# A change to a kernel

A Trainium2 kernel in Tile. Each change is traced through the code before it is run; then its result is given, and at the end why.

## The inputs

From the reference program:

~~~python
D_MODEL = 1024
BATCH = 1
SEQ = 512
DEPTH = 2
DEC_BATCH = 8
DEC_SEQ = 8
PAST_LEN = 2048
PAGE_SIZE = 128
N_META = 16
MIX_WIDTH = D_MODEL
SB_HEADS = 8
SB_WIDTH = MIX_WIDTH // 2
SB_HEAD_DIM = SB_WIDTH // SB_HEADS
SB_BIAS_INIT = -6.0
Q_BLOCK = 128
POOL_WINDOWS = (2, 4, 8, 16)
POOL_GROUPS = len(POOL_WINDOWS)
POOL_WIDTH = MIX_WIDTH // 2
POOL_GROUP_DIM = POOL_WIDTH // POOL_GROUPS
POOL_CTX = max(POOL_WINDOWS) - 1
LRU_WIDTH = D_MODEL
LRU_BLOCKS = 8
LRU_BLOCK_DIM = LRU_WIDTH // LRU_BLOCKS
LRU_CONV = 4
LRU_C = 8.0
FFN_DIM = 2816
FFN_CONV = 3
LN_EPS = 1e-5
DN_ALPHA = (2.0 * DEPTH) ** 0.25
DN_BETA = (8.0 * DEPTH) ** -0.25
N_SB_LAYERS = (DEPTH + 1) // 2
N_LRU_LAYERS = DEPTH // 2
kernel_name = 'hybrid_stickbreak_pool_rglru_convffn_step'
~~~

The reference program's inputs, by name, type and shape:

~~~text
x_prompt: float32 [1, 512, 1024]
x_sample: float32 [8, 8, 1024]
cache_sb_k: float32 [1, 160, 128, 8, 64]
cache_sb_v: float32 [1, 160, 128, 8, 64]
page_table: int32 [8, 16]
state_pool: float32 [1, 8, 15, 512]
state_lru_conv: float32 [1, 8, 3, 1024]
state_lru_h: float32 [1, 8, 1024]
state_ffn_conv: float32 [2, 8, 2, 2816]
meta_tokens: float32 [16, 1024]
sb_w_in: float32 [1, 1024, 2048]
sb_logit_bias: float32 [1, 8]
sb_w_out: float32 [1, 1024, 1024]
pool_w: float32 [1, 4, 128, 128]
pool_scale: float32 [1, 512]
lru_w_in: float32 [1, 1024, 2048]
lru_conv_w: float32 [1, 4, 1024]
lru_conv_b: float32 [1, 1024]
lru_w_a: float32 [1, 8, 128, 128]
lru_b_a: float32 [1, 1024]
lru_w_x: float32 [1, 8, 128, 128]
lru_b_x: float32 [1, 1024]
lru_lambda: float32 [1, 1024]
lru_w_out: float32 [1, 1024, 1024]
ffn_w_up: float32 [2, 1024, 5632]
ffn_conv_w: float32 [2, 3, 2816]
ffn_conv_b: float32 [2, 2816]
ffn_w_down: float32 [2, 2816, 1024]
ln_g: float32 [2, 2, 1024]
ln_b: float32 [2, 2, 1024]
~~~

## The kernel

This version passes the check below. Parts that the changes do not touch are left out, as marked.

~~~python
from contextlib import ExitStack, nullcontext
from collections import deque
from functools import partial
from itertools import chain
import concourse.bass as bass
import concourse.tile as tile
from concourse import mybir
from concourse._compat import with_exitstack
F32 = mybir.dt.float32
F32R = mybir.dt.float32r
BF16 = mybir.dt.bfloat16
I32 = mybir.dt.int32
AF = mybir.ActivationFunctionType
OP = mybir.AluOpType
PSUM = bass.MemoryType.PSUM
D = 1024
KB = 8
NMETA, SEQ = 16, 512
TP = NMETA + SEQ
NS, TS = 8, 8
T = TP + NS * TS
HEADS, HD = 8, 64
PAGE, NPAGES = 128, 16
FFN = 2816
FB = FFN // 128
LGROUPS = ((0, 3), (3, 8))
GROUPS = ((0, 8), (8, 16), (16, 22))
CW = 296
CH = ((0, CW), (CW, T))
SKIP = 14
CH2 = ((SKIP, CW), (CW, T))
ALPHA = 4.0 ** 0.25
EPS = 1e-5
NEG = -1e30
ORDER = ('w0 r0 r1 r2 r3 p0 g0 p1 B01 g1 r4 p2 r5 p3 E01 B23 g2 g3 w1 p4 r6 p5 E23 B45 r7 g4 p6 g5 p7 E45 B67 g6 g7 E67 '
         'o0 o1 o2 o3 o4 o5 o6 o7')
NR = 2
HPS, HPN, HP = 400, 200, 10
KEPT = 3
LAG = 2
STEP = 3.5
HQ, EP = 19, 14
PRO = 6
JOINT = 4
WINDOWS = (2, 4, 8, 16)
CTX = 15
BW = 3 + TP + NS * 11
XW = TP + NS * (1 + TS)
CX = ((0, XW // 2), (XW // 2, XW))
_SM = {}
# ... lines 51 to 55 left out
NSM = _n
_CN = {}
# ... lines 58 to 61 left out
NCN = _n
@with_exitstack
def trunk(ctx: ExitStack, tc: tile.TileContext, I, O):
    nc = tc.nc
    pe, act, dve, pool, sp = nc.tensor, nc.scalar, nc.vector, nc.gpsimd, nc.sync
    con = ctx.enter_context(tc.tile_pool(name="con", bufs=1))
    wp = ctx.enter_context(tc.tile_pool(name="wp", bufs=3))
    xo = ctx.enter_context(tc.tile_pool(name="xo", bufs=8))
    hq = ctx.enter_context(tc.tile_pool(name="hq", bufs=HQ))
    lp = ctx.enter_context(tc.tile_pool(name="lp", bufs=1))
    sm = con.tile([128, NSM], F32, name="sm")
    ident = con.tile([128, 128], F32, name="ident")
    pti = con.tile([1, NS * NPAGES], I32, name="pti")
    nhb = con.tile([128, 10], F32, name="nhb")
    def smc(k, i):
        a = _SM[k][0] + i
        return sm[:, a:a + 1]
    def smr(k):
        return sm[:, _SM[k][0]:_SM[k][1]]
    zero = con.tile([128, 1], F32, name="zero")
    dve.memset(zero, 0.0)
    junk = con.tile([128, 1], F32, name="junk")
    ones = con.tile([128, 128], F32, name="ones")
    dve.memset(ones, 1.0 / D)
    def split(h, l, src, le=None):
        act.activation(h, src, AF.Copy)
        (le or dve).tensor_tensor(l, src, h.bitcast(F32), op=OP.subtract)
    wcfg = {"n": 0, "pools": [(wp, "whl")], "dma": sp}
    def weights(src, nk, le=None, parts=1, between=None):
        raw = wp.tile([128, 1024], F32, tag="wraw", name="wraw", bufs=2)
        wpool, tag = wcfg["pools"][wcfg["n"] % len(wcfg["pools"])]
        wcfg["n"] += 1
        w = wpool.tile([128, 2, 1024], F32R, tag=tag, name="whl")
        step = nk * 128 // parts
        for i in range(parts):
            if len(src.shape) == 3:
                wcfg["dma"].dma_start(raw[:, :nk * 128].rearrange("p (b n) -> p b n", b=src.shape[1]), src)
            else:
                wcfg["dma"].dma_start(raw[:, i * step:i * step + step], src[:, i * step:i * step + step])
        for i in range(parts):
            c = slice(i * step, i * step + step)
            split(w[:, 0, c], w[:, 1, c], raw[:, c], le)
            if between is not None:
                between(i)
        return w
    def mm3(ps, w, xh, xl, lo, hi, nk, k0=0, k1=None):
        n = 3 * k0
        k1 = nk if k1 is None else k1
        for wi, x in ((0, xh), (1, xh), (0, xl)):
            for k in range(k0, k1):
                s = slice(k * 128, (k + 1) * 128)
                pe.matmul(ps, lhsT=w[:, wi, s], rhs=x[k][:, lo:hi],
                          start=(n == 0), stop=(n == 3 * nk - 1))
                n += 1
    def blk(name, dt=F32):
        return hq.tile([128, T], dt, tag="q", name=name)
    def pairA(pfx, i, n=T):
        return (xo.tile([128, XW], F32R, tag="xh", name=f"{pfx}h{i}")[:, :n],
                xo.tile([128, XW], F32R, tag="xl", name=f"{pfx}l{i}")[:, :n])
    def tilesA(pfx):
        t = [pairA(pfx, i) for i in range(KB)]
        return [a for a, _ in t], [b for _, b in t]
    def tilesB(pfx):
        return ([blk(f"{pfx}h{i}", F32R) for i in range(KB)], [blk(f"{pfx}l{i}", F32R) for i in range(KB)])
    rr = {0: [lp.tile([128, CW], F32, name=f"r0_{m}") for m in range(KB)]}
    psum, lpool = {}, {0: lp}
    class Residual:
        def __init__(self, wsrc, nk, ih, il, gain, ln, last=False, chunks=CH, keep=3):
            self.__dict__.update(wsrc=wsrc, nk=nk, ih=ih, il=il, gain=gain, ln=ln, last=last, chunks=chunks, keep=keep)
            self.w = {}
            self.pend = deque()
            self.c, self.rest, self.first, self.s, self.dev = {}, {}, {}, {}, {}
            self.xh = self.xl = None
        def x(self, ci, m):
            lo, hi = self.chunks[ci]
            return rr[ci][m][:, lo - CH[ci][0]:hi - CH[ci][0]]
        def lt(self, ci, tag):
            lo, hi = self.chunks[ci]
            tag += str(ci)
            return lpool[ci].tile([128, CH[ci][1] - CH[ci][0]], F32, tag=tag, name=tag, bufs=2 if tag[:2] == "sq" else 1)[:, :hi - lo]
        def ps(self, ci, name):
            lo, hi = self.chunks[ci]
            return psum["l"](name)[:, :hi - lo]
        def mms(self, ci):
# ... lines 146 to 148 left out
            for n, m in enumerate(range(KB) if ci == 0 else range(KB - 1, -1, -1)):
                w = self.w.pop(m, None)
                if w is None:
                    w = weights(self.wsrc[m], nk)
                if ci == 0 and m >= KB - self.keep:
                    self.w[m] = w
                p = psum["d"]("pr")[:, :hi - lo]
                mm3(p, w, self.ih, self.il, lo, hi, nk, 0, nk // 2)
                yield 0.19 * nk, 0.09 * nk
                mm3(p, w, self.ih, self.il, lo, hi, nk, nk // 2, nk)
                if prev is not None:
                    prev()
                prev = partial(self.post, ci, m, p, n)
                yield 0.19 * nk, 0.09 * nk
            self.finish(ci, prev)
        def both(self, nj):
# ... lines 165 to 167 left out
            seq += [(m, 1) for m in range(KB - 1, nj - 1, -1)]
            late = deque()
            for m, ci in seq:
                lo, hi = self.chunks[ci]
                if m not in ws:
                    ws[m] = weights(self.wsrc[m], nk)
                p = psum["d"]("pr")[:, :hi - lo]
                for k in (0, nk // 2):
                    mm3(p, ws[m], self.ih, self.il, lo, hi, nk, k, nk // 2 if k == 0 else nk)
                    if seen[0] == KB:
                        self.pop(late.popleft())
                if prev is not None:
                    prev()
                prev = partial(self.post, ci, m, p, seen[ci])
                seen[ci] += 1
                if ci:
                    del ws[m]
                if (m, ci) == (KB - 1, 0):
                    late.extend([1, 1, 2, 2] + [1] * (2 * (KB - nj) - 4))
# ... lines 187 to 189 left out
        def finish(self, ci, prev):
            self.pend.append(prev)
            self.pend.append(partial(self.stats, ci))
            for m in range(KB):
                self.pend.append(partial(self.urgent, HPN, self.norm, ci, m))
        def urgent(self, n, f, *args):
            with tc.high_priority(n):
                f(*args)
        def post(self, ci, m, p, n):
            x = self.x(ci, m)
            dve.scalar_tensor_tensor(x, x, self.gain, p, op0=OP.mult, op1=OP.add)
            if n == 0:
                self.c[ci] = [self.lt(ci, t) for t in ("S1", "S2")]
                self.rest[ci] = []
                q = self.ps(ci, "sh")
                pe.matmul(q, lhsT=ones, rhs=x, start=True, stop=True)
                self.s[ci] = q
                if "hold" not in psum:
                    self.s[ci] = self.lt(ci, "s")
                    act.activation(self.s[ci], q, AF.Copy)
            S1, S2 = self.c[ci]
            dve.scalar_tensor_tensor(x, self.s[ci], -float(KB), x, op0=OP.mult, op1=OP.add)
# ... lines 212 to 216 left out
            act.activation(sq, x, AF.Square)
            if self.last and ci == 1 and n >= KB - NR:
                self.rest[ci].append((x, sq))
            else:
                dve.tensor_tensor(S1, self.first.pop(ci, S1), x, op=OP.add)
                pool.tensor_tensor(S2, S2, sq, op=OP.add)
        def stats(self, ci):
            S1, S2 = self.c[ci]
            del self.s[ci]
            mu, q2 = self.ps(ci, "mu"), self.ps(ci, "q2")
            rest = self.rest[ci]
            for p, S, k in ((mu, S1, 0), (q2, S2, 1)):
                for i, r in enumerate([S] + [x[k] for x in rest]):
                    pe.matmul(p, lhsT=ones, rhs=r, start=i == 0, stop=i == len(rest))
            self.c[ci] = mu, q2
            self.urgent(HPS, self.deviation, ci, S1, S2)
        def deviation(self, ci, S1, S2):
            mu, q2 = self.c[ci]
            act.activation(S1, mu, AF.Square)
            act.activation(junk, mu[:, :1], AF.Abs_reciprocal_sqrt, scale=0.0, bias=ones[:, :1])
            self.dev[ci] = dve.scalar_tensor_tensor(S2, q2, EPS, S1, op0=OP.add, op1=OP.subtract)
            act.activation(S1, S2, AF.Abs_reciprocal_sqrt)
            t = self.lt(ci, "sq")
            dve.scalar_tensor_tensor(t, S1, -0.5, S1, op0=OP.mult, op1=OP.mult)
            dve.tensor_tensor(t, t, S2, op=OP.mult)
            dve.scalar_tensor_tensor(q2, t, 1.5, S1, op0=OP.add, op1=OP.mult)
            if not self.last and self.xh is None:
                self.xh, self.xl = tilesB("x")
        def norm(self, ci, m):
            lo, hi = self.chunks[ci]
            mu, rs = self.c[ci]
            x = self.x(ci, m)
            g, b = smc("lng", self.ln * 8 + m), smc("lnb", self.ln * 8 + m)
            with tc.issue_after(self.dev[ci].ins):
                dve.tensor_tensor(x, x, mu, op=OP.subtract)
            dve.scalar_tensor_tensor(x, x, g, rs, op0=OP.mult, op1=OP.mult)
            act.activation(x, x, AF.Identity, bias=b)
            if self.last:
                sp.dma_start(O["y"][:, m, lo - SKIP:hi - SKIP], x)
            else:
                h = self.xh[m][:, lo:hi]
                act.activation(h, x, AF.Copy)
                pool.tensor_tensor(self.xl[m][:, lo:hi], x, h.bitcast(F32), op=OP.subtract)
        def pop(self, n=1):
            for _ in range(n):
                if self.pend:
                    self.pend.popleft()()
        def second(self):
            for k, _ in enumerate(self.mms(1)):
                if k == 0:
                    self.pop()
                elif k >= 2:
                    self.pop(1 if k < 12 else 2)
    with ExitStack() as c1:
        kvp = c1.enter_context(tc.tile_pool(name="kvp", bufs=3))
        p1 = c1.enter_context(tc.tile_pool(name="p1", bufs=1))
        tp = c1.enter_context(tc.tile_pool(name="tp", bufs=7))
        ps = c1.enter_context(tc.tile_pool(name="ps1", bufs=1, space=PSUM))
        def pst(tag, name):
            return ps.tile([128, 512], F32, tag=tag, name=name, bufs={"d": 2, "z": 2, "t": 2}.get(tag, 1))
        psum["d"] = partial(pst, "d")
        psum["l"] = partial(pst, "z")
        def tmp(name, dt=F32, n=T):
            return hq.tile([128, n], dt, tag="q", name=name)
        def small(name):
            return tp.tile([128, 257], F32, tag="s", name=name)
        xh, xl = tilesA("x")
        def load_x():
            lo, hi = CH[0]
            for i in range(KB):
                sp.dma_start(rr[0][i], I["xT"][:, i, lo:hi])
                split(xh[i][:, lo:hi], xl[i][:, lo:hi], rr[0][i])
        raw = wp.tile([128, 1024], F32, tag="wraw", name="wraw", bufs=2)
        w0 = wp.tile([128, 2, 1024], F32R, tag="whl", name="whl")
        xr = []
        for i in range(KB):
            if i % 2 == 0:
                sp.dma_start(raw[:, i * 128:i * 128 + 256], I["w_qk"][0][:, i * 128:i * 128 + 256])
            xr.append(tmp(f"xr{i}", n=T - CW))
            sp.dma_start(xr[i], I["xT"][:, i, CH[1][0]:])
        for i in range(KB):
            if i % 2 == 0:
                c = slice(i * 128, i * 128 + 256)
                split(w0[:, 0, c], w0[:, 1, c], raw[:, c])
            split(xh[i][:, CH[1][0]:], xl[i][:, CH[1][0]:], xr[i])
        wqk = [w0, weights(I["w_qk"][1], KB)]
        load_x()
# ... lines 304 to 309 left out
        cn = p1.tile([128, 66], F32, name="cn")
        sp.dma_start(cn, I["const"][:, _CN["inv"][0]:])
        mk = tmp("mk")
        sp.dma_start(mk[:, :464], I["const"][:, 128:592])
        mb = p1.tile([128, 128 + 464], BF16, name="mb")
# ... lines 315 to 320 left out
        def qk(m, ch, w):
            lo, hi = CH[ch]
            p = pst("d", "pqk")[:, :hi - lo]
            for k in (0, 4):
                mm3(p, w, xh, xl, lo, hi, KB, k, k + 4)
                if k == 0:
                    yield 1.5, 0.73
            if m < 4:
                act.activation(qT[m][:, lo:hi], p, AF.Copy)
            else:
                act.activation(kT[m - 4][:, lo:hi], p, AF.Copy)
                if ch == 0:
                    sp.dma_start(O["kT"][:, m - 4, :], kT[m - 4])
            yield 1.5, 0.73
        order = [(0, 1)]
        for m in range(1, KB):
# ... lines 337 to 345 left out
        for b in range(2):
            t = p1.tile([128, 4, 4, 32], F32, name=f"qb{b}")
# ... lines 348 to 354 left out
        qt = p1.tile([128, 4, 32], F32, name="qt")
# ... lines 356 to 360 left out
        qz = [[p1.tile([128, 128], F32, name=f"qz{h2}_{i}") for i in range(2)] for h2 in range(2)]
        for h2 in range(2):
            for t in qz[h2]:
                pool.memset(t[64 - h2 * 64:128 - h2 * 64, :], 0.0)
        ots = p1.tile([128, 4, 80], F32, name="ots")
        st = {}
        def weigh(z, n, bias, nbias, carry, new):
            sg = new("sg")
            kp = new("kp")
            act.activation(sg[:, :n], z[:, :n], AF.Sigmoid, bias=bias, scale=0.125)
            act.activation(kp[:, :n], z[:, :n], AF.Sigmoid, bias=nbias, scale=-0.125)
            dve.tensor_tensor_scan(kp[:, n - 1::-1], kp[:, n - 1::-1], zero.to_broadcast([128, n]),
                                   1.0 if carry is None else carry, op0=OP.mult, op1=OP.add)
            if carry is None:
                dve.tensor_tensor(sg[:, :n - 1], sg[:, :n - 1], kp[:, 1:n], op=OP.mult)
            else:
                pool.tensor_copy(kp[:, n:n + 1], carry)
                dve.tensor_tensor(sg[:, :n], sg[:, :n], kp[:, 1:n + 1], op=OP.mult)
            return sg, kp[:, 0:1]
        def g_v():
            v.extend(hq.tile([128, 512], F32, tag="q", name=f"v{i}") for i in range(5))
            for half in range(2):
                w = [weights(I["w_v"][2 * half + i], KB) for i in range(2)]
                for i in range(5):
                    n = 128 if i < 4 else T - SEQ
                    p = pst("d", "pv")[:n, :256]
                    j = 0
                    for k in range(KB):
                        s = slice((k % 4) * 256, (k % 4 + 1) * 256)
                        for x, wi in ((xh, 0), (xl, 0), (xh, 1)):
                            pe.matmul(p, lhsT=x[k][:, i * 128:i * 128 + n], rhs=w[k // 4][:, wi, s],
                                      start=(j == 0), stop=(j == 3 * KB - 1))
                            j += 1
                    act.activation(v[i][:n, half * 256:(half + 1) * 256], p, AF.Copy)
                    if half == 1:
                        sp.dma_start(O["v"][i * 128:i * 128 + n, :], v[i][:n, :])
                    yield 2.6, 0.6
            st["v"] = True
        def g_qk():
            for m in range(KB - KEPT, KB):
                yield from qk(m, 0, wqk[m])
        def g_pool():
            pout = p1.tile([128, 4, 1 + NS, CTX], F32, name="pout")
            sp.dma_start(pout[:, :, 1:, :], I["st_pool"])
            dd = {}
            for g in (3, 2, 1, 0):
                w = weights(I["w_u"][g], KB)
                if g == 0:
                    wpl = weights(I["w_pool"], 4)
                W = WINDOWS[g]
                ue = [tmp(f"ue{g}"), small(f"us{g}")]
                nP = CTX + TP
                nS = NS * (CTX + TS)
                pool.memset(ue[0][:, :CTX], 0.0)
                us = ue[1][:, :nS].rearrange("p (s n) -> p s n", s=NS)
                pool.tensor_copy(us[:, :, :CTX], pout[:, g, 1:, :])
                for lo, hi in CH:
                    p = pst("d", "pu")[:, :hi - lo]
                    mm3(p, w, xh, xl, lo, hi, KB, 0, 4)
                    yield 1.5, 0.73
                    mm3(p, w, xh, xl, lo, hi, KB, 4, 8)
                    e = min(hi, TP)
                    act.activation(ue[0][:, CTX + lo:CTX + e], p[:, :e - lo], AF.Copy)
                    if hi > TP:
                        act.activation(us[:, :, CTX:], p[:, TP - lo:].rearrange("p (s n) -> p s n", s=NS), AF.Copy)
                    yield 1.5, 0.73
                pool.tensor_copy(pout[:, g, 0, :], ue[0][:, nP - CTX:nP])
                pool.tensor_copy(pout[:, g, 1:, :], us[:, :, TS:])
                d = ue[0]
                for part, n in ((0, nP), (1, nS)):
                    s = ue[part]
                    step = 1
                    while step < W:
                        s2 = (small if part else tmp)(f"s{g}_{part}_{step}")
                        dve.tensor_tensor(s2[:, step * 2 - 1:n], s[:, step * 2 - 1:n], s[:, step - 1:n - step],
                                          op=OP.add)
                        s = s2
                        step *= 2
                    if part == 0:
                        m = small(f"pm{g}")
                        dve.tensor_tensor(m[:, :16], s[:, CTX:CTX + 16], cn[:, g * 16:g * 16 + 16], op=OP.mult)
                        dve.tensor_tensor(m[:, :16], m[:, :16], ue[0][:, CTX:CTX + 16], op=OP.subtract)
                        dve.scalar_tensor_tensor(d[:, CTX:n], s[:, CTX:n], 1.0 / W, ue[0][:, CTX:n],
                                                 op0=OP.mult, op1=OP.subtract)
                        dve.tensor_copy(d[:, CTX:CTX + 16], m[:, :16])
                    else:
                        sv = s[:, :n].rearrange("p (s n) -> p s n", s=NS)[:, :, CTX:]
                        ds = p1.tile([128, NS * TS], F32, name=f"ds{g}")
                        dve.scalar_tensor_tensor(ds.rearrange("p (s n) -> p s n", s=NS), sv, 1.0 / W,
                                                 us[:, :, CTX:], op0=OP.mult, op1=OP.subtract)
                dd[g] = d, ds
            sp.dma_start(O["pool"], pout)
            oh, ol = st["o"] = tilesA("o")
            def parts(g):
                d, ds = dd[g]
                dh, dl = tmp(f"dh{g}", F32R), tmp(f"dl{g}", F32R)
                split(dh[:, :TP], dl[:, :TP], d[:, CTX:CTX + TP])
                split(dh[:, TP:], dl[:, TP:], ds)
                return g, dh, dl
            nxt = parts(3)
            for g in (2, 1, 0, None):
                g0, dh, dl = nxt
                if g is not None:
                    nxt = parts(g)
                yield 0.0
                for lo, hi in CH:
                    p = pst("d", "pp")[:, :hi - lo]
                    j = 0
                    for wi, x in ((0, dh), (0, dl), (1, dh)):
                        pe.matmul(p, lhsT=wpl[:, wi, g0 * 128:g0 * 128 + 128], rhs=x[:, lo:hi],
                                  start=(j == 0), stop=(j == 2))
                        j += 1
                    sc = smc("psc", g0)
                    act.activation(oh[4 + g0][:, lo:hi], p, AF.Copy, scale=sc)
                    dve.scalar_tensor_tensor(ol[4 + g0][:, lo:hi], p, sc, oh[4 + g0][:, lo:hi].bitcast(F32),
                                             op0=OP.mult, op1=OP.subtract)
                yield 0.8
        def g_prompt():
            oh, ol = st["o"]
            acc, zq, aq = {}, deque(), deque()
            def zs(c, i, h2):
                h, n = 2 * c + h2, 128 * (i + 1)
                rows = slice(h2 * 64, h2 * 64 + 64)
                q = qz[h2][i % 2]
                pool.tensor_copy(q[rows, :], qT[c][rows, i * 128:n])
                z = pst("z", "zp")
                pe.matmul(z[:, :n], lhsT=q, rhs=kT[c][:, :n], start=True, stop=False)
                pe.matmul(z[:, i * 128:n], lhsT=idb, rhs=cmb, start=False, stop=True)
                return weigh(z, n, smc("hb", h), nhb[:, h:h + 1], None, tmp)[0]
            def tr(c, i, h2, a):
                n = 128 * (i + 1)
                t = pst("t", "tpp")
                for k in range(i + 1):
                    pe.transpose(t[:, k * 128:k * 128 + 128], a[:, k * 128:k * 128 + 128], ident)
                A = p1.tile([128, 512], F32, tag="at", name=f"at{c}_{i}_{h2}", bufs=4)
                act.activation(A[:, :n], t[:, :n], AF.Copy)
                return A
            def av(c, i, at):
                if i == 0:
                    acc[c] = pst("op", "op")
                o, n = acc[c], 128 * (i + 1)
                for k in range(i + 1):
                    for h2 in range(2):
                        h = 2 * c + h2
                        pe.matmul(o[h2 * 64:h2 * 64 + 64, i * 128:n], lhsT=v[k][:, h * 64:h * 64 + 64],
                                  rhs=at[h2][:, k * 128:k * 128 + 128], start=(k == 0), stop=(k == i))
                if i == 3:
                    split(oh[c][:, :SEQ], ol[c][:, :SEQ], o)
            steps = [(c, i, h2) for c in range(4) for i in range(4) for h2 in range(2)]
            for s in steps + [None] * (LAG + 3):
                if s is not None:
                    zq.append((s, zs(*s)))
                    yield 0.25 * (s[1] + 1)
                if len(zq) > LAG or (s is None and zq):
                    (c, i, h2), a = zq.popleft()
                    aq.append(((c, i), tr(c, i, h2, a)))
                    yield 0.12 * (i + 1)
                if len(aq) > 2 or (s is None and len(aq) > 1):
                    at = [aq.popleft(), aq.popleft()]
                    av(*at[0][0], [x[1] for x in at])
                    yield 0.3 * (at[0][0][1] + 1)
        def g_tail():
            z = pst("z", "zt")
            z2 = pst("z", "zt2")
            for c in range(4):
                pe.matmul(z[c * 32:c * 32 + 32, :], lhsT=qt[:, c, :], rhs=kT[c][:, :512], start=True, stop=True)
            for c in range(4):
                pe.matmul(z2[c * 32:c * 32 + 32, :16], lhsT=qt[:, c, :], rhs=kT[c][:, 512:TP],
                          start=True, stop=False)
            pe.matmul(z2[:, :16], lhsT=idb, rhs=tmb, start=False, stop=True)
            tb, tnb = smc("hbr", 1), nhb[:, 9:10]
            a2, carry = weigh(z2, 16, tb, tnb, None, small)
            a1, _ = weigh(z, 512, tb, tnb, carry, tmp)
            yield 0.6
            t = pst("t", "tt")
            for k in range(4):
                pe.transpose(t[:, k * 128:k * 128 + 128], a1[:, k * 128:k * 128 + 128], ident)
            an1 = tmp("an1")
            act.activation(an1[:, :512], t, AF.Copy)
            t = pst("t", "tt")
            pe.transpose(t[:16, :128], a2[:, :16], ident)
            an2 = small("an2")
            act.activation(an2[:16, :128], t[:16, :128], AF.Copy)
            yield 1.5, 0.73
            o = pst("op", "op")
            for k in range(5):
                for c in range(4):
                    l = an1[:, k * 128 + c * 32:k * 128 + c * 32 + 32] if k < 4 else an2[:16, c * 32:c * 32 + 32]
                    vv = v[k] if k < 4 else v[4][:16]
                    pe.matmul(o[c * 32:c * 32 + 32, :128], lhsT=l, rhs=vv[:, c * 128:c * 128 + 128],
                              start=(k == 0), stop=(k == 4))
            ot = small("ot")
            act.activation(ot[:, :128], o[:, :128], AF.Copy)
            t = pst("t", "tt")
            pe.transpose(t[:, :128], ot[:, :128], ident)
            tv = t[:, :128].rearrange("p (c h q) -> p c h q", c=4, h=2)
            for h2 in range(2):
                rows = slice(h2 * 64, h2 * 64 + 64)
                dve.tensor_copy(ots[rows, :, :16], tv[rows, :, h2, :])
            yield 2.0
        def g_out():
            st["res"] = Residual(I["w_o"], KB, *st["o"], ALPHA, 0, keep=2)
            yield from st["res"].mms(0)
        def g_sample():
            hp = partial(tc.high_priority, HP)
            sb, snb = smc("hbr", 0), nhb[:, 8:9]
            last = NPAGES // 2 - 1
            units = [(r, u) for r in range(4) for u in [None] + list(range(last, -1, -1))]
            paged = [x for x in units if x[1] is not None]
            carry, acc, kts, vts, an0 = {}, {}, {}, {}, {}
            page = {}
            def load(src, tiles, n):
# ... lines 573 to 575 left out
                t = tiles[r, u] = kvp.tile([128, 2, 2, 512], F32, tag=src, name=src)
                for b in range(2):
                    for j in range(2):
                        g = (2 * r + b) * NPAGES + 2 * u + j
                        if g not in page:
                            page[g] = nc.values_load(
                                pti[0:1, g:g + 1], engines=(mybir.EngineType.SP,), min_val=0,
                                max_val=I["ck"].shape[0] - 1,
                                skip_runtime_bounds_check_because="page ids index the pool")
                        pg = page[g] if src == "ck" else page.pop(g)
                        sp.dma_start(t[:, b, j, :], I[src][bass.ds(pg, 1)].rearrange("o p n -> (o p) n"))
            def logits(r, u):
                z = pst("z", "zs")
                if u is None:
                    for b in range(2):
                        for c in range(4):
                            pe.matmul(z[c * 32:c * 32 + 32, :80], lhsT=qb[b][:, c, r, :], rhs=kT[c][:, SEQ:T],
                                      start=(b == 0), stop=False)
                    pe.matmul(z[:, :80], lhsT=idb, rhs=smb[:, r * 80:r * 80 + 80], start=False, stop=True)
                    return z, 80
                kt = kts.pop((r, u))
                for b in range(2):
                    for c in range(4):
                        pe.matmul(z[c * 32:c * 32 + 32, :256].rearrange("p (j n) -> p j n", j=2),
                                  lhsT=qb[b][:, c, r, :], rhs=kt[:, b, :, c * 128:c * 128 + 128],
                                  start=(b == 0), stop=(b == 1))
                return z, 256
            def soften(r, z, n):
                a, carry[r] = weigh(z, n, sb, snb, carry.get(r), small)
                return a
            def transp(r, u, a):
                t = pst("t", "ts")
                an = small("an0" if u is None else "an")
                if u is None:
                    an0[r] = an
                    pe.transpose(t[:80, :128], a[:, :80], ident)
                    act.activation(an[:80, :128], t[:80, :128], AF.Copy)
                else:
                    for j in range(2):
                        pe.transpose(t[:, j * 128:j * 128 + 128], a[:, j * 128:j * 128 + 128], ident)
                    act.activation(an[:, :256], t[:, :256], AF.Copy)
                return an
            def weighted(r, u, an):
                if u == last:
                    acc[r] = pst("os", "av").rearrange("p (b n) -> p b n", b=2)[:, :, :128]
                av, vt = acc[r], vts.pop((r, u))
                for j in range(2):
                    for c in range(4):
                        pe.matmul(av[c * 32:c * 32 + 32], lhsT=an[:, j * 128 + c * 32:j * 128 + c * 32 + 32],
                                  rhs=vt[:, :, j, c * 128:c * 128 + 128],
                                  start=(u == last and j == 0), stop=False, skip_group_check=True)
                if u == 0:
                    for c in range(4):
                        for b in range(2):
                            pe.matmul(av[c * 32:c * 32 + 32, b, :], lhsT=an0[r][:80, c * 32:c * 32 + 32],
                                      rhs=v[4][:80, c * 128:c * 128 + 128], start=False, stop=(b == 1),
                                      skip_group_check=True)
# ... lines 633 to 637 left out
            def finish(r, os_):
                t = pst("t", "ts")
                pe.transpose(t[:, :128], os_[:, 128:256], ident)
                tv = t[:, :128].rearrange("p (c b h q) -> p c b h q", c=4, b=2, h=2)
                for h2 in range(2):
                    rows = slice(h2 * 64, h2 * 64 + 64)
                    dve.tensor_copy(ots[rows, :, 16 + r * 16:32 + r * 16].rearrange("p c (b q) -> p c b q", b=2),
                                    tv[rows, :, :, h2, :])
            for n in range(2):
                load("ck", kts, n)
            load("cv", vts, 0)
            a, an, done = None, None, None
            nk, nv, clk = 2, 1, 0.0
            for k in range(-1, len(units) + 1):
                cur = units[k] if 0 <= k < len(units) else None
                nxt = units[k + 1] if k + 1 < len(units) else None
                prev = units[k - 1] if k >= 1 else None
                if prev is not None and prev[1] == 0:
                    while "v" not in st:
                        clk -= spend(next(fill))
                fin = None
                if nxt is not None:
                    if nxt[1] is not None:
                        load("ck", kts, nk)
                        load("cv", vts, nv)
                        nk, nv = nk + 1, nv + 1
                    with hp():
                        z = logits(*nxt)
                if prev is not None and prev[1] is not None:
                    with hp():
                        fin = weighted(*prev, an)
                with hp():
                    an_ = transp(*cur, a) if cur is not None else None
                    if nxt is not None:
                        a = soften(nxt[0], *z)
                    if done is not None:
                        finish(*done)
                an, done = an_, fin
                clk += STEP
                while clk > 0.0:
                    f = next(fill, None)
                    if f is None:
                        break
                    clk -= spend(f)
            finish(*done) if done is not None else None
        def spend(f):
            return f[0] if isinstance(f, tuple) else f
        fill = chain(g_qk(), g_v(), g_pool(), g_prompt(), g_tail(), g_out())
        with tc.manual_schedule(engines={mybir.EngineType.PE}):
            g_sample()
            for _ in fill:
                pass
        oh, ol = st["o"]
        for c in range(4):
            split(oh[c][:, SEQ:], ol[c][:, SEQ:], ots[:, c, :])
        res = st["res"]
    rp = ctx.enter_context(tc.tile_pool(name="rp", bufs=1))
    lpool[1] = rp
    ps = ctx.enter_context(tc.tile_pool(name="ps2", bufs=1, space=PSUM))
    w2 = ctx.enter_context(tc.tile_pool(name="w2", bufs=3))
    ep = ctx.enter_context(tc.tile_pool(name="ep", bufs=EP))
    wcfg.update(pools=[(wp, "whl"), (w2, "w2")], dma=sp)
    def pd(name, n=512):
        return ps.tile([128, 512], F32, tag="d", name=name, bufs=4)[:, :n]
    psum["d"] = pd
    psum["l"] = lambda name: ps.tile([128, 512], F32, tag="l", name=name, bufs=4)
    psum["hold"] = True
    def et(name, dt=F32, n=BW):
        return ep.tile([128, n], dt, tag="e", name=name)
    rr[1] = [rp.tile([128, T - CW], F32, name=f"r1_{m}") for m in range(KB)]
    for m in range(KB):
        sp.dma_start(rr[1][m], I["xT"][:, m, CH[1][0]:])
    def evac_ext(e, p, lo, hi, k):
        z = min(hi, TP)
        act.activation(e[:, k + lo:k + z], p[:, :z - lo], AF.Copy)
        if hi > TP:
            ev = e[:, k + TP:k + TP + NS * (k + TS)].rearrange("p (s n) -> p s n", s=NS)
            act.activation(ev[:, :, k:], p[:, TP - lo:].rearrange("p (s n) -> p s n", s=NS), AF.Copy)
    def ext_view(e, k):
        return e[:, k + TP:k + TP + NS * (k + TS)].rearrange("p (s n) -> p s n", s=NS)
    def ffn(L, res, last):
        xh, xl = res.xh, res.xl
        chunks = res.chunks
        skip = chunks[0][0]
        fst = rp.tile([128, FB, NS, 2], F32, tag="fst", name=f"fst{L}")
        sp.dma_start(fst, I["st_ffn"][L])
        fout = rp.tile([128, FB, 1 + NS, 2], F32, tag="fout", name=f"fout{L}")
        es, ts = {}, {}
        def g_chunk(j, w, ci):
            lo, hi = chunks[ci]
            p = pd("pg", hi - lo)
            mm3(p, w, xh, xl, lo, hi, KB, 0, 4)
            yield
            mm3(p, w, xh, xl, lo, hi, KB, 4, 8)
            if ci == 0:
                e = es[j] = et(f"ge{j}")
                pool.memset(e[:, :2 + skip], 0.0)
                pool.tensor_copy(ext_view(e, 2)[:, :, :2], fst[:, j])
            evac_ext(es[j], p, lo, hi, 2)
            yield
        def conv(j):
            e = es.pop(j)
            ev = ext_view(e, 2)
            pool.tensor_copy(fout[:, j, 0, :], e[:, TP:TP + 2])
# ... lines 742 to 745 left out
            t = ts[j] = et(f"gc{j}")
            dve.tensor_scalar(t[:, :n], e[:, :n], cws[0], smc("fcb", L * FB + j), op0=OP.mult, op1=OP.add)
            dve.scalar_tensor_tensor(t[:, :n], e[:, 1:n + 1], cws[1], t[:, :n], op0=OP.mult, op1=OP.add)
            dve.scalar_tensor_tensor(t[:, :n], e[:, 2:n + 2], cws[2], t[:, :n], op0=OP.mult, op1=OP.add)
            act.activation(t[:, :n], t[:, :n], AF.Gelu_apprx_tanh)
        def val(j):
            t = ts.pop(j)
            tv = t[:, 2 + TP:2 + TP + NS * (TS + 2)].rearrange("p (s n) -> p s n", s=NS)[:, :, :TS]
            wv = weights(I["w_vv"][L, j], KB)
# ... lines 755 to 763 left out
            h, l = pairA("f", j)
            split(h[:, skip:], l[:, skip:], f[:, skip:], pool)
            return h, l
        ws = {}
        n = 0
        for j in range(PRO):
            ws[j] = weights(I["w_g"][L, j], KB, pool)
            for _ in g_chunk(j, ws[j], 0):
                if n == 0:
                    res.pop()
                elif n >= 2:
                    res.pop(2)
                n += 1
        res.pop(99)
        for j in range(PRO):
            for _ in g_chunk(j, ws[j], 1):
                pass
            conv(j)
        for gi, (a, b) in enumerate(GROUPS):
# ... lines 783 to 793 left out
            if gi < len(GROUPS) - 1:
                for m in range(KB):
                    w = weights(I[f"w_d{gi}"][L, m], nk)
                    for ci, (lo, hi) in enumerate(chunks):
                        p = pd("pdn", hi - lo)
                        mm3(p, w, hh, hl, lo, hi, nk)
                        x = rr[ci][m][:, lo - CH[ci][0]:]
                        dve.scalar_tensor_tensor(x, x, ALPHA if gi == 0 else 1.0, p, op0=OP.mult, op1=OP.add)
            else:
# ... lines 803 to 808 left out
    lst = rp.tile([128, KB, NS, 3], F32, tag="fst", name="lst")
    sp.dma_start(lst, I["st_conv"])
    lco = rp.tile([128, KB, 1 + NS, 3], F32, name="lco")
    lho = rp.tile([128, KB, 1 + NS], F32, name="lho")
    lm = smr("lam")
    sc4 = con.tile([128, KB], F32, name="sc4")
    w1 = con.tile([128, 4, KB], F32, name="w1")
    dve.tensor_scalar(w1[:, 0], lm, -1.0, None, op0=OP.mult)
    dve.tensor_tensor(w1[:, 1], lm, w1[:, 0], op=OP.max)
    act.activation(w1[:, 1], w1[:, 1], AF.Sigmoid, scale=-1.0)
    dve.tensor_scalar(w1[:, 2], w1[:, 1], -1.0, 2.0, op0=OP.mult, op1=OP.add)
    dve.reciprocal(w1[:, 2], w1[:, 2])
# ... lines 821 to 830 left out
    sc8 = con.tile([128, KB], F32, name="sc8")
    dve.tensor_scalar(sc8, w1[:, 0], -16.0, None, op0=OP.mult)
    xh, xl = res.xh, res.xl
    es, gts, xcs, hss = {}, {}, {}, {}
    ys, wgas, rgs, igs = {}, {}, {}, {}
    def rec_c(i, w, ci):
        lo, hi = CH[ci]
        p = pd("prc", hi - lo)
        mm3(p, w, xh, xl, lo, hi, KB, 0, 4)
        yield
        mm3(p, w, xh, xl, lo, hi, KB, 4, 8)
        if ci == 0:
            e = es[i] = et(f"re{i}")
            pool.memset(e[:, :3], 0.0)
            pool.tensor_copy(ext_view(e, 3)[:, :, :3], lst[:, i])
        evac_ext(es[i], p, lo, hi, 3)
        yield
    def gate_c(i, w, ci):
        lo, hi = CH[ci]
        p = pd("pgt", hi - lo)
        mm3(p, w, xh, xl, lo, hi, KB, 0, 4)
        yield
        mm3(p, w, xh, xl, lo, hi, KB, 4, 8)
        if ci == 0:
            gts[i] = blk(f"gt{i}")
        act.activation(gts[i][:, lo:hi], p, AF.Copy)
        yield
    def conv4(i):
        e = es.pop(i)
        ev = ext_view(e, 3)
        pool.tensor_copy(lco[:, i, 0, :], e[:, TP:TP + 3])
        pool.tensor_copy(lco[:, i, 1:, :], ev[:, :, TS:])
        n = TP + NS * (TS + 3)
        cws = [smc("lcw", k * 8 + i) for k in range(4)]
        t = et(f"rt{i}")
        act.activation(t[:, :n], e[:, :n], AF.Identity, scale=cws[0], bias=smc("lcb", i))
        dve.scalar_tensor_tensor(t[:, :n], e[:, 1:n + 1], cws[1], t[:, :n], op0=OP.mult, op1=OP.add)
        dve.scalar_tensor_tensor(t[:, :n], e[:, 2:n + 2], cws[2], t[:, :n], op0=OP.mult, op1=OP.add)
# ... lines 869 to 874 left out
        dve.tensor_copy(ch, xc)
        pool.tensor_tensor(cl, xc, ch.bitcast(F32), op=OP.subtract)
        xcs[i] = xc, ch, cl
    def starts(t):
        return t[:, TP:XW].rearrange("p (s n) -> p s n", s=NS)[:, :, 0:1]
    def tokens(t):
        return t[:, TP:XW].rearrange("p (s n) -> p s n", s=NS)[:, :, 1:]
    order = {}
    def after(key):
        return tc.issue_after(order[key].ins) if key in order else nullcontext()
    def gates(i):
# ... lines 886 to 888 left out
        with after("sqrt"):
            for k, (dst, bn) in enumerate(((rgs[i], "lba"), (igs[i], "lbx"))):
                for lo, hi in CX:
                    p = psum["l"]("pga")[:, :hi - lo]
                    j = 0
                    for wi, x in ((0, ch), (1, ch), (0, cl)):
                        pe.matmul(p, lhsT=wga[:, wi, c0 + k * 128:c0 + k * 128 + 128], rhs=x[:, lo:hi],
                                  start=(j == 0), stop=(j == 2))
                        j += 1
                    order["sig"] = act.activation(dst[:, lo:hi], p, AF.Sigmoid, bias=smc(bn, i))
    def lru(ids):
        ws = {}
        with after("sig"), after("gelu"):
            for i in ids:
                w = ws[i] = et(f"aa{i}", n=XW)
                act.activation(w, rgs[i], AF.Exp, scale=sc8[:, i:i + 1])
            for i in ids:
                order["tanh"] = act.activation(rgs[i], rgs[i], AF.Tanh, scale=sc4[:, i:i + 1])
        for i in ids:
            w, rg, ig = ws[i], rgs.pop(i), igs.pop(i)
            xc = xcs.pop(i)[0]
            pool.tensor_tensor(ig, ig, xc, op=OP.mult)
            t = et(f"nt{i}", n=XW)
# ... lines 912 to 925 left out
    def gelu(ids):
        with after("sig"):
            for i in ids:
                order["gelu"] = act.activation(gts[i], gts[i], AF.Gelu_apprx_tanh)
    def fin(i):
        hs, y = hss.pop(i), gts.pop(i)
        dve.tensor_tensor(y[:, :TP], y[:, :TP], hs[:, :TP], op=OP.mult)
        yv = y[:, TP:].rearrange("p (s n) -> p s n", s=NS)
        dve.tensor_tensor(yv, yv, tokens(hs), op=OP.mult)
        h, l = ys[i] = pairA("y", i)
        dve.tensor_copy(h, y)
        pool.tensor_tensor(l, y, h.bitcast(F32), op=OP.subtract)
    seq = [("r", 0), ("r", 1), ("r", 2), ("r", 3), ("g", 0)]
    ws = {}
# ... lines 940 to 995 left out
_OUTS = {"y": (128, KB, T - SKIP), "kT": (128, 4, T), "v": (T, 512), "pool": (128, 4, 1 + NS, CTX),
# ... lines 997 to 1000 left out
    def put(k, a):
        lo, hi = _CN[k]
        c[:, lo:hi] = a.reshape(128, hi - lo)
# ... lines 1004 to 1016 left out
def _pack(inp):
    import numpy as np
    A = {k: np.asarray(a) for k, a in inp.items()}
    ac = np.ascontiguousarray
    out = {}
    def feat(a):
        f = a.shape[-1] // 128
        return np.moveaxis(a.reshape(a.shape[:-1] + (f, 128)), -1, 0)
    def wblk(w):
        k, m = w.shape
        return ac(w.reshape(k // 128, 128, m // 128, 128).transpose(2, 1, 0, 3).reshape(m // 128, 128, k))
# ... lines 1028 to 1054 left out
    def put(k, a):
        lo, hi = _SM[k]
        sm[:, lo:hi] = a.reshape(128, hi - lo)
# ... lines 1058 to 1077 left out
    def tok(a):
        a = np.moveaxis(a, (1, 0), (-2, -1))
        return a.reshape(a.shape[:-2] + (-1,))
# ... lines 1081 to 1088 left out
def kernel(**inputs):
    import concourse.bacc as _bacc
    from concourse.bass_utils import run_bass_kernel_spmd as _run
    arrays = _pack(inputs)
    nc = _bacc.Bacc("TRN2", target_bir_lowering=False, num_devices=1)
    ins = {k: nc.dram_tensor("in_" + k, a.shape, mybir.dt.from_np(a.dtype), kind="ExternalInput").ap()
           for k, a in arrays.items()}
    outs = {k: nc.dram_tensor("out_" + k, s, F32, kind="ExternalOutput").ap() for k, s in _OUTS.items()}
    with tile.TileContext(nc, schedule_with_timeline_sim=True) as tc:
        trunk(tc, ins, outs)
    r = _run(nc, [{"in_" + k: a for k, a in arrays.items()}], core_ids=[0])
    return _unpack({k: r.results[0]["out_" + k] for k in _OUTS})
~~~

## The check

Each version is built for the chip and then run in the instruction-level simulator with its race detector on. The run must end, and the outputs must be finite and agree with the reference within bounds. A version can fail by a data race, a semaphore race, a deadlock, NaN or inf, wrong values, a read of memory that it has not written, or a refusal by the build. The simulator fills memory that was never written with NaN and refuses most reads of bytes that still belong to an earlier tile. Tile gives a tile its slot at its first write; tiles of one tag take their slots in the order in which the code first writes them, while other ready work may be reordered; a deadlock over slots is found when the kernel is built.

## Change 1, to the kernel above

~~~diff
--- before.py
+++ after.py
@@ -403,9 +403,29 @@
             pout = p1.tile([128, 4, 1 + NS, CTX], F32, name="pout")
             sp.dma_start(pout[:, :, 1:, :], I["st_pool"])
             dd = {}
+            oh, ol = st["o"] = tilesA("o")
+            def mixed(g):
+                d, ds = dd.pop(g)
+                dh, dl = tmp(f"dh{g}", F32R), tmp(f"dl{g}", F32R)
+                split(dh[:, :TP], dl[:, :TP], d[:, CTX:CTX + TP])
+                split(dh[:, TP:], dl[:, TP:], ds)
+                del d, ds
+                yield 0.0
+                for lo, hi in CH:
+                    p = pst("d", "pp")[:, :hi - lo]
+                    j = 0
+                    for wi, x in ((0, dh), (1, dh), (0, dl)):
+                        pe.matmul(p, lhsT=wpl[:, wi, g * 128:g * 128 + 128], rhs=x[:, lo:hi],
+                                  start=(j == 0), stop=(j == 2))
+                        j += 1
+                    sc = smc("psc", g)
+                    act.activation(oh[4 + g][:, lo:hi], p, AF.Copy, scale=sc)
+                    dve.scalar_tensor_tensor(ol[4 + g][:, lo:hi], p, sc, oh[4 + g][:, lo:hi].bitcast(F32),
+                                             op0=OP.mult, op1=OP.subtract)
+                yield 0.8
             for g in (3, 2, 1, 0):
                 w = weights(I["w_u"][g], KB)
-                if g == 0:
+                if g == 2:
                     wpl = weights(I["w_pool"], 4)
                 W = WINDOWS[g]
                 ue = [tmp(f"ue{g}"), small(f"us{g}")]
@@ -449,32 +469,13 @@
                         dve.scalar_tensor_tensor(ds.rearrange("p (s n) -> p s n", s=NS), sv, 1.0 / W,
                                                  us[:, :, CTX:], op0=OP.mult, op1=OP.subtract)
                 dd[g] = d, ds
+                del d, ds, s, s2, ue, us, sv, m
+                if g < 2:
+                    yield from mixed(g + 2)
             sp.dma_start(O["pool"], pout)
-            oh, ol = st["o"] = tilesA("o")
-            def parts(g):
-                d, ds = dd[g]
-                dh, dl = tmp(f"dh{g}", F32R), tmp(f"dl{g}", F32R)
-                split(dh[:, :TP], dl[:, :TP], d[:, CTX:CTX + TP])
-                split(dh[:, TP:], dl[:, TP:], ds)
-                return g, dh, dl
-            nxt = parts(3)
-            for g in (2, 1, 0, None):
-                g0, dh, dl = nxt
-                if g is not None:
-                    nxt = parts(g)
-                yield 0.0
-                for lo, hi in CH:
-                    p = pst("d", "pp")[:, :hi - lo]
-                    j = 0
-                    for wi, x in ((0, dh), (0, dl), (1, dh)):
-                        pe.matmul(p, lhsT=wpl[:, wi, g0 * 128:g0 * 128 + 128], rhs=x[:, lo:hi],
-                                  start=(j == 0), stop=(j == 2))
-                        j += 1
-                    sc = smc("psc", g0)
-                    act.activation(oh[4 + g0][:, lo:hi], p, AF.Copy, scale=sc)
-                    dve.scalar_tensor_tensor(ol[4 + g0][:, lo:hi], p, sc, oh[4 + g0][:, lo:hi].bitcast(F32),
-                                             op0=OP.mult, op1=OP.subtract)
-                yield 0.8
+            yield from mixed(1)
+            st["mix"] = mixed(0)
+            next(st["mix"])
         def g_prompt():
             oh, ol = st["o"]
             acc, zq, aq = {}, deque(), deque()
@@ -511,6 +512,11 @@
                 if s is not None:
                     zq.append((s, zs(*s)))
                     yield 0.25 * (s[1] + 1)
+                if s == steps[1]:
+                    yield from st.pop("mix")
+                if s is None and "tail" not in st:
+                    st["tail"] = g_tail()
+                    yield next(st["tail"])
                 if len(zq) > LAG or (s is None and zq):
                     (c, i, h2), a = zq.popleft()
                     aq.append(((c, i), tr(c, i, h2, a)))
@@ -682,7 +688,7 @@
             finish(*done) if done is not None else None
         def spend(f):
             return f[0] if isinstance(f, tuple) else f
-        fill = chain(g_qk(), g_v(), g_pool(), g_prompt(), g_tail(), g_out())
+        fill = chain(g_qk(), g_v(), g_pool(), g_prompt(), (f for f in iter(lambda: next(st["tail"], None), None)), g_out())
         with tc.manual_schedule(engines={mybir.EngineType.PE}):
             g_sample()
             for _ in fill:
~~~

### Trace

1. The hunks, in order.
- Hunk 1: `tilesA("o")` moves from after the pool loop to before it (pool `xo`, tags `xh` and `xl`). A generator `mixed(g)` takes `dh`/`dl` from tag `q`, two `pp` tiles from PSUM tag `d`, and writes `oh[4 + g]`, `ol[4 + g]`. The order of its three product terms changes. `wpl` is loaded at `g == 2` instead of `g == 0` (tags `wraw`, `whl`).
- Hunk 2: names are deleted after each group, and `yield from mixed(g + 2)` runs for g = 1 and g = 0. `parts` and its loop go. `mixed(1)` runs in full, and `mixed(0)` is started with `next`.
- Hunk 3: `g_prompt` finishes `st["mix"]` at `steps[1]` and starts `g_tail` at its first `None` step.
- Hunk 4: `fill` drains the already started `g_tail` through `iter(lambda: ...)`.

2. Do the deleted names all exist on each trip? In `for part, n in ((0, nP), (1, nS))`, part 0 binds `m`, and part 1 binds `sv` and `ds`. The `while step < W` loop runs at least once for W = 2, so `s2` is bound. `d`, `ue`, `us`, `s` are bound too. The `mixed` body has its own `d, ds` from `dd.pop(g)`. `del` raises nothing.

3. Is `wpl` bound and written before its first reader? Trip order is g = 3, 2, 1, 0. `wpl` is made on the g = 2 trip, and the first `mixed` call is on the g = 1 trip. For slots, `whl` has 3: the sequence is w_u[2], wpl, w_u[1], w_u[0]. The last takes the slot of w_u[2], whose matmuls precede it. `wpl` is filled by `split` over nk = 4, columns 0 to 511, and read at `g * 128` up to 511. This place is sound.

4. The product terms `((0, dh), (1, dh), (0, dl))` are the same three in another order: w_hi·d_hi, w_lo·d_hi, w_hi·d_lo. `start` is at j = 0 and `stop` at j = 2, in one private bank. Only rounding can change.

5. Next, the moved `tilesA("o")`. The call itself takes no slots; a tile takes one at its first write. `pairA` gives tag `xh` and tag `xl` in pool `xo`, and `xo` has `bufs=8`. `xh, xl = tilesA("x")` has 8 + 8 tiles, all written in `load_x` and the prologue, so both tags are full while the x tiles live. The first o tile written can have a slot only after some x tile is released, that is, after that tile's last reader.

6. Who reads x last? In `g_pool`, each group runs `mm3(p, w, xh, xl, lo, hi, KB, 0, 4)` and `mm3(..., 4, 8)` for both chunks. Together these read `x[k]` for every k from 0 to 7, of both `xh` and `xl`. The g = 0 trip does so after the g = 1 trip. Before the change, the first o write came after the g = 0 trip, so every x tile had had its last projection reader traced ahead of it.

7. Now the g = 1 trip by hand. Its `pu` matmuls run, the window sums follow, `dd[1]` is set, then `if g < 2` enters `mixed(3)`. It splits `dh`, `dl`, yields 0.0, and then for chunk (0, 296) takes `p = pst("d", "pp")` and issues three matmuls. `act.activation(oh[7][:, lo:hi], p, ...)` is the first write of any o tile in tag `xh`, and the `dve.scalar_tensor_tensor(ol[7]...)` is the first in tag `xl`. All 8 slots of each tag still belong to x tiles, each of which is to be read by the g = 0 projections. So the ACT write of `oh[7]` must come after at least one x tile has been read by the g = 0 matmuls.

8. Can the g = 0 matmuls go ahead of that ACT write? They are later in code, but on another engine, so the question is one of resources. `pst` gives tag `d` two slots. `mixed(3)` takes both: `pp` for chunk 0 and `pp` for chunk (296, 592). The g = 0 trip then asks `pst("d", "pu")` for its first bank. Tiles of one tag are first written in code order, and the PE runs under `tc.manual_schedule`, so `pu` cannot overtake either `pp`. It needs the first `pp` released, and that `pp` is read by the ACT write to `oh[7]` and the DVE write to `ol[7]`, which wait for x slots.

9. The cycle closes:
- `oh[7]` first write waits for release of an `xh` slot.
- The release waits for the g = 0 `mm3` reads.
- Those wait for a `d` bank.
- The bank waits for the reads of `pp`, which are the instructions that write `oh[7]`/`ol[7]`.

Could the second `pp` free a bank instead? Its readers write the same `oh[7]` and `ol[7]`, so they need the same slot. Could an x tile have no g = 0 reader? No, since `for k in range(k0, k1)` covers 0 to 7 over the two calls. Could interleaved sample work help? `logits`, `transp` and the printed part of `weighted` use tags `z`, `t` and `os`; none releases an x tile or a `d` bank. The unseen parts of `load` and `weighted` cannot remove the g = 0 readers that are printed.

10. The remaining places, briefly. `st["mix"]` is popped once, at `steps[1]`, after `next` has brought it to its `yield 0.0`. The `"tail" not in st` test starts `g_tail` once. In `fill`, the lambda reads `st["tail"]` only when the chain reaches it, after `g_prompt`, and `None` never occurs as a yielded value, because `g_tail` yields 0.6, a tuple and 2.0. `g_tail` then holds its `z` tiles only as inputs of `weigh`, already traced by its first yield. The `q` tag holds more tiles at once or fewer depending on unseen lines, so its total cannot be formed; it is not needed for the finding.

11. Weighing. The name, weight and generator changes close. The early write of `oh[7]`, one trip before the x tiles' last readers, makes a circular wait over `xo` tags with 8 slots and PSUM tag `d` with 2. It does not depend on timing, since PE order is fixed and tags are served in code order. It is a wait rather than a bad read, because the slot is never handed over. The forecast is that the build finds a deadlock over slots while scheduling.

Verdict before the run: it deadlocks (chance of passing: 3 in 100).

### Result

The version deadlocked.

~~~text
DeadlockException: Deadlock detected!
Tile pu_2078 (needed by I-2079, InstMatmult from kernel.py::113) is waiting for a slot of tag 'd' of pool 'ps1' (bufs=2); all of that tag's slots are held by pp_2057, pp_2063.
Tile oh7_1482 (needed by I-2061, InstActivation from kernel.py::422) is waiting for a slot of tag 'xh' of pool 'xo' (bufs=8); all of that tag's slots are held by xh0_99, xh1_101, xh2_103, xh3_105, xh4_107, xh5_109, xh6_111, xh7_113.
Tile wraw_3842 (needed by I-3844, InstDMACopy from kernel.py::100) is waiting for a slot of tag 'wraw' (without tag= or offset=, a tile's tag is its name) of pool 'wp' (bufs=2); all of that tag's slots are held by wraw_3665, wraw_3755.
Tile cv_2121 (needed by I-2122, InstDMACopy from kernel.py::592) is waiting for a slot of tag 'cv' (without tag= or offset=, a tile's tag is its name) of pool 'kvp' (bufs=3); all of that tag's slots are held by cv_1801, cv_1922, cv_2000.
Tile whl_3666 (needed by I-3668, InstActivation from kernel.py::87) is waiting for a slot of tag 'whl' (without tag= or offset=, a tile's tag is its name) of pool 'wp' (bufs=3); all of that tag's slots are held by whl_1685, whl_2070, whl_3585.
If the tiles on a line above must be live at the same time, raise bufs= for their tag or give some of them another tag.
  line 1103, in kernel: with tile.TileContext(nc, schedule_with_timeline_sim=True) as tc:
~~~

## Trying a fix

Steps 7 to 9 found this cycle. `pu_2078` is the g = 0 projection's bank, `pp_2057` and `pp_2063` are the two banks of `mixed(3)`, and `oh7_1482` is its first write, with `xh0_99` to `xh7_113` holding the 8 slots. A repair must trace every projection before any `mixed` output.

~~~diff
--- before.py
+++ after.py
@@ -471,6 +471,7 @@
                 dd[g] = d, ds
                 del d, ds, s, s2, ue, us, sv, m
-                if g < 2:
-                    yield from mixed(g + 2)
+                if g == 0:
+                    yield from mixed(3)
+                    yield from mixed(2)
             sp.dma_start(O["pool"], pout)
             yield from mixed(1)
~~~

At g = 0 both chunks' `mm3` calls come before `mixed(3)`, so x tiles can be released before `oh[7]` is written. Four `d` tiles and one `dh`/`dl` pair make six tiles of tag `q`, against seven at the kernel's original peak. `wpl` still fits its three slots. The remaining risk is the early `g_tail`: its `a2` keeps a small tile longer beside the sample work, which by the printed count still fits seven. Chance of passing: 84 in 100.

The patched version passed the check.

The run confirms that the slot cycle is gone; it was not a run on a chip. The patch cures the fault and gives up `mixed(3)` ahead of the g = 0 trip. The load of `wpl` at `g == 2` is now earlier than needed. "must trace every projection" is too strong: the message also offers "raise bufs=". The forecast's "printed count" of small tiles rests partly on left-out lines of `weighted`.

## Why change 1 failed

The deciding rule is that a slot passes on only after the last access to its tile, and that the tiles of one tag are first written in code order. Both come from the stated check and from how Tile releases tiles.

Before the change there was no `mixed`; the same mixing work, the loop over `parts`, stood after the g loop. Every projection that reads the x tiles therefore preceded, in PE order, the `pp` matmuls that feed the first o write, and no reader of x was left waiting for a `d` bank.

The `wraw`, `whl` and `cv` lines of the message are likely work queued behind the cycle.

On a chip. The build stops while the instructions are being ordered, so no program exists and nothing reaches a chip.

The trace in hindsight. Steps 7 to 9 decided it. Step 10 holds: `g_tail` yields 0.6, a tuple and 2.0, of which `yield next(st["tail"])` passes on 0.6 inside `g_prompt` and the drain meets the rest, so `None` never appears. The patched version keeps the early tail start, the `iter` drain and the split run of `mixed(0)`, and it passed with them in place. Step 9 covered the left-out parts of `load` and `weighted` by the printed g = 0 readers, which suffices.

To carry over. When a first write into a full tag is moved ahead of the last readers of the tiles holding it, check whether those readers need a slot, such as a PSUM bank, that is freed only after that write.
